# A change to a kernel

A Trainium2 kernel in raw Bass. Each change is traced through the code before it is run; then its result is given, and at the end why.

## The inputs

From the reference program:

~~~python
D_MODEL = 1024
BATCH = 1
SEQ = 512
DEPTH = 1
HEAD_DIM = 64
SB_HEADS = 8
SA_HEADS = 8
SA_KV_HEADS = 2
IDX_HEADS = 8
IDX_DIM = 32
TOPK_MAX = 256
Q_BLOCK = 128
D_FF = 4 * D_MODEL
EPS = 1e-6
SB_W = SB_HEADS * HEAD_DIM
SA_QW = SA_HEADS * HEAD_DIM
SA_KVW = SA_KV_HEADS * HEAD_DIM
IDX_QW = IDX_HEADS * IDX_DIM
SPLIT_SIZES = (SB_W, SB_W, SB_W, SA_QW, SA_KVW, SA_KVW, IDX_QW, IDX_DIM, IDX_HEADS, D_MODEL, D_MODEL)
PROJ_W = SB_W * 3 + SA_QW + 2 * SA_KVW + IDX_QW + IDX_DIM + IDX_HEADS + 2 * D_MODEL
kernel_name = "hybrid_stickbreak_dsa_gated_block"
_drawn_inputs = setup_inputs
def setup_inputs(seed: int = 0) -> dict:
    key = jax.random.key(seed)
    ks = jax.random.split(key, 16)
    L = DEPTH
    def nrm(k, shape, fan_in):
        return jax.random.normal(k, shape, jnp.float32) * (fan_in ** -0.5)
    def gain(k, shape):
        return 1.0 + 0.02 * jax.random.normal(k, shape, jnp.float32)
    return {
        "x": jax.random.normal(ks[0], (BATCH, SEQ, D_MODEL), jnp.float32),
        "norm_mix": gain(ks[1], (L, D_MODEL)),
        "w_in": nrm(ks[2], (L, D_MODEL, PROJ_W), D_MODEL),
        "q_norm_sb": gain(ks[3], (L, HEAD_DIM)),
        "k_norm_sb": gain(ks[4], (L, HEAD_DIM)),
        "q_norm_sa": gain(ks[5], (L, HEAD_DIM)),
        "k_norm_sa": gain(ks[6], (L, HEAD_DIM)),
        "w_branch_sb": nrm(ks[7], (L, SB_W, D_MODEL), SB_W),
        "w_branch_sa": nrm(ks[8], (L, SA_QW, D_MODEL), SA_QW),
        "w_out": nrm(ks[9], (L, D_MODEL, D_MODEL), D_MODEL),
        "norm_mlp": gain(ks[10], (L, D_MODEL)),
        "w_ff1": nrm(ks[11], (L, D_MODEL, D_FF), D_MODEL),
        "w_ff2": nrm(ks[12], (L, D_FF, D_MODEL), D_FF),
    }
def setup_inputs(seed=0):
    import zlib
    import numpy as np
    out = dict(_drawn_inputs(seed))
    spreads = {}
    factors = {'q_norm_sb': 8.0, 'k_norm_sb': 8.0, 'q_norm_sa': 8.0, 'k_norm_sa': 8.0, 'norm_mlp': 3.367}
    for name, (base, spread) in spreads.items():
        noise = np.random.default_rng([zlib.crc32(name.encode()), seed]).standard_normal(out[name].shape)
        drawn = base * np.exp(spread * noise) if base else spread * noise
        out[name] = __import__('jax').numpy.asarray(drawn.astype(out[name].dtype))
    for name, factor in factors.items():
        out[name] = (out[name] * factor).astype(out[name].dtype)
    return out
~~~

## The kernel

This version passes the check below. Parts that the changes do not touch are left out, as marked.

~~~python
from contextlib import ExitStack
import concourse.bass as bass
from concourse import mybir
ALU = mybir.AluOpType
ACT = mybir.ActivationFunctionType
AX = mybir.AxisListType
F32 = mybir.dt.float32
F32R = mybir.dt.float32r
I32 = mybir.dt.int32
BF16 = mybir.dt.bfloat16
P = 128
S = 512
D = 1024
FF = 4 * D
TB = S // P
KD = D // P
HD = 64
SBH = 8
SAH, SAKV = 8, 2
GQ = SAH // SAKV
IXH, IXD = 8, 32
TOPK = min(256, S // 4)
EPS = 1e-6
MASKED = -1e30
TAKEN = -3e38
C_QSB, C_KSB, C_VSB, C_QSA, C_KVI = 0, 512, 1024, 1536, 2048
C_KW = 2560
C_GATE = 2600
RAW, CUT, SLAB = 4, 2, 2048
GROUPS = [C_KVI, C_QSB, C_KSB, C_QSA, C_VSB]
KVI, QSB, KSB, QSA, VSB = range(5)
SL_PROJ = 0
SL_GATE = SL_PROJ + 2 * len(GROUPS)
SL_BR = SL_GATE + 8
SL_OUT = SL_BR + 4
SL_FF = SL_OUT + 4
FG = 4
SL_END = SL_FF + 8 * FG
ZCOL = [0, 512, 1024, 896]
ZW = 1280
WARM = (8, 13)
def block_kernel(nc, x, norm_mix, w_in, q_norm_sb, k_norm_sb, q_norm_sa, k_norm_sa,
                 w_branch_sb, w_branch_sa, w_out, norm_mlp, w_ff1, w_ff2, out):
    ctx = ExitStack()
    with ctx:
        def sb(name, shape, dt, where=ctx):
            return where.enter_context(nc.sbuf_tensor(name, shape, dt))
        def sem(name):
            return ctx.enter_context(nc.semaphore(name))
        raw = sb("raw", [P, RAW, SLAB], F32)
        cut_hi = sb("cut_hi", [P, CUT, SLAB], F32R)
        cut_lo = sb("cut_lo", [P, CUT, SLAB], F32R)
        a_hi = sb("a_hi", [P, KD, S], F32R)
        a_lo = sb("a_lo", [P, KD, S], F32R)
        gates = sb("gates", [P, 16, S], F32)
        qz_sb = sb("qz_sb", [P, SBH, S], F32)
# ... lines 57 to 97 left out
        def slot(j, n=1):
            return gates[:, j:j + n, :].rearrange("p a b -> p (a b)")
        x_tok = gates[:, 0:8, :].rearrange("p (m a) b -> p m (a b)", m=TB)
        xres = x_tok
        SQ = 8
        def rows_t(u):
            return slot((10 if u < 8 else 12) + u % 2)
# ... lines 105 to 107 left out
        qixT = [slot(3), slot(4)]
        kw_sb = slot(6)
        kz_ix = gates[:, 12:16, :]
# ... lines 111 to 114 left out
        MOFF = [0, 128, 384, 768]
        topmask = [topm[:, MOFF[b]:MOFF[b] + (b + 1) * P] for b in range(TB)]
# ... lines 117 to 122 left out
        ps = ctx.enter_context(nc.psum_tensor("ps", [P, 8 * S], F32))
        def bank(j, a=0, b=S):
            return ps[:, j * S + a:j * S + b]
# ... lines 126 to 129 left out
        hi_done, lo_done, half_done = sem("hi_done"), sem("lo_done"), sem("half_done")
# ... lines 131 to 136 left out
        proj_done, sq_done, ss_done, hr_done = sem("proj_done"), sem("sq_done"), sem("ss_done"), sem("hr_done")
        proj_out, tr_done, tr_out = sem("proj_out"), sem("tr_done"), sem("tr_out")
        kix_done, kix_out, kix_rep, wT_done, w_ready = sem("kix_done"), sem("kix_out"), sem("kix_rep"), sem("wT_done"), sem("w_ready")
        rel_done, relu_done, score_done, causal_done, mask_ready, kix_zero, q_zero = sem("rel_done"), sem("relu_done"), sem("score_done"), sem("causal_done"), sem("mask_ready"), sem("kix_zero"), sem("q_zero")
# ... lines 141 to 153 left out
        def rows(w, r0, nk, c0, nc_):
            return w[r0:r0 + nk * P, c0:c0 + nc_].rearrange("(k p) c -> p k c", p=P)
        x_d = x[0]
        win, wsb, wsa, wout, wf1, wf2 = w_in[0], w_branch_sb[0], w_branch_sa[0], w_out[0], w_ff1[0], w_ff2[0]
        def slab_source(i):
# ... lines 159 to 163 left out
            if i < SL_OUT:
# ... lines 165 to 168 left out
                return [(64 * g, 64, 4, wsa[256 * g:256 * g + 256, c0:c0 + 512].rearrange("(r d) c -> d r c", d=HD))
                        for g in range(SAKV)]
            if i < SL_FF:
                n, half = divmod(i - SL_OUT, 2)
                return [(0, P, 4, rows(wout, half * 512, 4, n * 512, 512))]
            g, j = divmod(i - SL_FF, 8)
            if j < 4:
                return [(0, P, 8, rows(wf1, 0, 8, 1024 * g + 256 * j, 256))]
            n, half = divmod(j - 4, 2)
            return [(0, P, 4, rows(wf2, 1024 * g + half * 512, 4, n * 512, 512))]
        def slab_arrived(i):
            n = sum(len(slab_source(j)) for j in range(i % RAW, i + 1, RAW))
            return raw_in[i % RAW], 16 * n
        def slab_used(i):
            if i < SL_GATE:
                g, half = divmod(i - SL_PROJ, 2)
                return (proj_done, 4 * g + 4) if half or g == 0 else (half_done, g)
            if i < SL_BR:
                return gate_done, 2 * (i - SL_GATE) + 2
            if i < SL_OUT:
                return br_done, 4 * (i - SL_BR) + 4
            if i < SL_FF:
                n, half = divmod(i - SL_OUT, 2)
                return (wo_done, 4 * n + 4) if half or n == 1 else (half_done, len(GROUPS))
            g, j = divmod(i - SL_FF, 8)
            if j < 4:
                return f1_done, 8 * g + 2 * j + 2
            n, half = divmod(j - 4, 2)
            return (f2_done, 8 * g + 4 * n + 4) if half else (half_done, len(GROUPS) + 2 * g + n + 1)
        def cut_slot(i, part, k, nk):
            w = SLAB // nk
            slab = part[:, i % CUT, :]
            if i == SL_FF:
                slab = cut3_hi if part is cut_hi else cut3_lo
            return slab[:, k * w:(k + 1) * w]
        def act_cut(i):
            nc.scalar.wait_ge(*slab_arrived(i))
            if i >= CUT and i != SL_FF:
                nc.scalar.wait_ge(*slab_used(i - CUT))
            nc.scalar.activation(cut_slot(i, cut_hi, 0, 1), raw[:, i % RAW, :], ACT.Copy).then_inc(hi_done, 1)
        def dve_cut(i):
            nc.vector.wait_ge(hi_done, i + 1)
            nc.vector.tensor_tensor(cut_slot(i, cut_lo, 0, 1), raw[:, i % RAW, :], cut_slot(i, cut_hi, 0, 1).bitcast(F32),
                                    ALU.subtract).then_inc(lo_done, 1)
        def stationary_weights(i, k, nk, col, dst, rhs_hi, rhs_lo, start, stop):
            w_hi = cut_slot(i, cut_hi, k, nk)[:, col:col + P]
            w_lo = cut_slot(i, cut_lo, k, nk)[:, col:col + P]
            nc.tensor.matmul(dst, w_hi, rhs_hi, start=start, stop=False)
            nc.tensor.matmul(dst, w_hi, rhs_lo, start=False, stop=False)
            return nc.tensor.matmul(dst, w_lo, rhs_hi, start=False, stop=stop)
        def moving_weights(i, k, dst, l_hi, l_lo, start, stop):
            w_hi, w_lo = cut_slot(i, cut_hi, k, 4), cut_slot(i, cut_lo, k, 4)
            nc.tensor.matmul(dst, l_hi, w_hi, start=start, stop=False)
            nc.tensor.matmul(dst, l_hi, w_lo, start=False, stop=False)
            return nc.tensor.matmul(dst, l_lo, w_hi, start=False, stop=stop)
        def sa_head(n):
            r, g = divmod(n % 8, SAKV)
            return GQ * g + r
        block = ctx.enter_context(nc.Block())
        @block.sync
        def _(sp):
            def load(i):
                if i >= RAW:
                    sp.wait_ge(lo_done, i - RAW + 1)
                for p0, np_, nk, src in slab_source(i):
                    dst = raw[p0:p0 + np_, i % RAW, :].rearrange("p (k c) -> p k c", k=nk)
                    sp.dma_start(dst, src).then_inc(raw_in[i % RAW], 16)
            sp.dma_start(x_tok[:, 0, :], x_d[0:P, :]).then_inc(x_in[0], 16)
            sp.dma_start(gain_rows[0:8, :], norm_mix[0].rearrange("(a b) -> a b", b=P)).then_inc(gains_in, 16)
# ... lines 238 to 251 left out
            for q in range(4):
                sp.dma_start(kz_ix[32 * q:32 * q + 32, q, :], kw_sb[0:IXD, :]).then_inc(kix_rep, 16)
            for i in range(6, SL_OUT + 4):
                load(i)
# ... lines 256 to 266 left out
        def _(pool):
            count = [0]
            def link(ins):
                count[0] += 1
                ins.then_inc(pool_self, 1)
                pool.wait_ge(pool_self, count[0])
            pool.memset(minus_half[:, :], -0.5)
            link(pool.memset(ident[:, :], 0.0))
            pool.affine_select(out=ident[:, :], in_=ident[:, :], compare_op=ALU.not_equal, fill=1.0, base=0,
                               pattern=[[-1, P]], channel_multiplier=1).then_inc(ident_done, 1)
            pool.memset(const_f[:, 0, :], -1.0)
            pool.memset(const_f[:, 1, :], -1.0)
            link(pool.memset(const_f[:, 2, :], 0.0))
            pool.affine_select(out=const_f[:, 0, :], in_=const_f[:, 0, :], compare_op=ALU.is_ge, fill=0.0, base=0,
                               pattern=[[-1, P]], channel_multiplier=1)
            pool.affine_select(out=const_f[:, 2, :], in_=const_f[:, 2, :], compare_op=ALU.is_gt, fill=MASKED, base=0,
                               pattern=[[1, P]], channel_multiplier=-1).then_inc(const_made, 1)
            def rows_rsqrt(m):
                pool.wait_ge(row_sq, m + 1)
                link(pool.tensor_scalar(row_ms[:, m:m + 1], row_ss[:, m:m + 1], 1.0 / D, EPS, ALU.mult, ALU.add))
                pool.tensor_tensor(row_r[:, m:m + 1], row_ms[:, m:m + 1], minus_half[:, 0:1],
                                   ALU.pow).then_inc(row_ready, 1)
            for m in range(TB):
                rows_rsqrt(m)
            n_norm = 0
            for g in range(4):
                if g == QSB:
                    for b in range(1, TB):
                        pool.wait_ge(score_done, 8 * b)
                        diag = topmask[b][:, b * P:(b + 1) * P]
                        pool.affine_select(out=diag, in_=diag, compare_op=ALU.is_ge, fill=MASKED, base=0,
                                           pattern=[[-1, P]], channel_multiplier=1).then_inc(causal_done, 1)
                nh = 2 if g == KVI else 8
                for m in range(TB):
                    if g == KVI and m == 2:
                        pool.memset(kz_ix, 0.0).then_inc(kix_zero, 1)
                        pool.memset(kz_sa[:, :, :], 0.0).then_inc(q_zero, 1)
                    pool.wait_ge(ss_done, n_norm + 1)
                    j = n_norm % 2
                    link(pool.tensor_scalar(head_ms[:, j, 0:nh], head_ss[:, j, 0:nh], 1.0 / HD, EPS, ALU.mult, ALU.add))
                    pool.tensor_tensor(head_r[:, j, 0:nh], head_ms[:, j, 0:nh], minus_half[:, 0:nh],
                                       ALU.pow).then_inc(hr_done, 1)
                    n_norm += 1
                if g == KVI:
                    pool.memset(qz_sb[:, :, :], 0.0).then_inc(q_zero, 1)
                if g == QSB:
                    link(pool.iota(dist_i, pattern=[[-1, S]], base=S - P, channel_multiplier=1))
                    pool.tensor_copy(dist[:, :], dist_i).then_inc(dist_done, 1)
                    link(pool.memset(topmask[0], 0.0))
                    pool.affine_select(out=topmask[0], in_=topmask[0], compare_op=ALU.is_ge, fill=MASKED, base=0,
                                       pattern=[[-1, P]], channel_multiplier=1).then_inc(mask0, 1)
            pool.wait_ge(z_done, 8)
            for n in range(32):
# ... lines 320 to 323 left out
                if n % 8 == 0:
                    if b:
                        pool.wait_ge(mask_ready, b)
                    link(pool.tensor_scalar(bias, dist[:, (3 - b) * P:S], -0.5, None, ALU.mult))
                    pool.tensor_tensor(bias, bias, topmask[b], ALU.add).then_inc(bias_done, 1)
                else:
                    pool.wait_ge(bias_done, n)
                    pool.tensor_scalar(bias, sa_bias[(n - 1) % 4][:, 0:w], 2.0 ** (sa_head(n - 1) - sa_head(n)), None,
                                       ALU.mult).then_inc(bias_done, 1)
            for f in range(8):
# ... lines 334 to 337 left out
            for c in range(FF // P):
                pool.wait_ge(f1_hi, c + 1)
                pool.tensor_tensor(a_lo[:, c % KD, :], ff_sq[c % 2], a_hi[:, c % KD, :].bitcast(F32),
                                   ALU.subtract).then_inc(f1_cut, 1)
        @block.scalar
        def _(act):
            A = nc.scalar.activation
            def norm_square(m, src, junk):
                A(junk, src, ACT.Square, accum_out=row_ss[:, m:m + 1]).then_inc(row_sq, 1)
            def norm_hi(u, dst):
                m, hf = divmod(u % 8, 2)
                act.wait_ge(nt_gained, u + 1)
                A(dst[:, 4 * hf:4 * hf + 4, m * P:(m + 1) * P],
                  rows_t(u).rearrange("p (a b) -> p a b", a=4), ACT.Copy).then_inc(nt_hi, 1)
            nc.scalar.preload_act_table_set("natural_log_exp_and_others")
            for m in range(TB):
# ... lines 354 to 357 left out
                if m == 0:
                    act.wait_ge(gain_t, 1)
                    A(gain[:, :], bank(7, 0, 20), ACT.Copy).then_inc(gain_ready, 1)
                    norm_hi(0, a_hi)
                    norm_hi(1, a_hi)
# ... lines 363 to 370 left out
            for j in (16, 18):
                A(gain[:, j:j + 1], gain[:, j:j + 1], ACT.Copy, scale=HD ** -0.5).then_inc(gain_ready, 1)
            act.wait_ge(kw_in, 16)
            A(kw_hi, kw_raw, ACT.Copy).then_inc(kw_hi_done, 1)
            def square(n):
                g, m = divmod(n, TB)
                act.wait_ge(proj_done, n + 1)
                if n >= 1:
                    act.wait_ge(ss_done, n)
                w = P if g == KVI else S
                A(slot(2)[:, 0:w], bank(m, 0, w), ACT.Square).then_inc(sq_done, 1)
            def turned(n):
# ... lines 383 to 385 left out
                if g == KVI:
# ... lines 387 to 389 left out
                    A(qixT[0][:, t], bank(b, P, 2 * P), ACT.Copy)
                    A(qixT[1][:, t], bank(b, 2 * P, 3 * P), ACT.Copy).then_inc(tr_out, 1)
                elif g == QSB:
                    for q in range(2):
                        p = slice(64 * q, 64 * q + 64)
                        ins = A(qz_sb[p, q::2, t], bank(b)[p, :].rearrange("p (a b) -> p a b", a=4), ACT.Copy,
                                scale=gain[p, 16:17])
                    ins.then_inc(tr_out, 1)
                else:
                    dst, gj = {KSB: (kT_sb, 17), QSA: (qT_sa, 18)}[g]
                    A(dst[:, :, t], bank(b).rearrange("p (a b) -> p a b", a=4), ACT.Copy,
                      scale=gain[:, gj:gj + 1]).then_inc(tr_out, 1)
            for g in range(5):
                if g == KVI:
                    for m in range(3):
                        square(m)
                else:
                    if g == QSB:
                        act.wait_ge(gain_ready, 3)
                        act.wait_ge(q_zero, 1)
                    if g == KSB:
                        act.wait_ge(q_zero, 2)
                    for m in range(TB):
                        turned(4 * (g - 1) + m)
                if g != QSB:
                    act_cut(2 * g + 2)
                if g == QSB:
                    act.wait_ge(wT_done, 1)
                    A(w_tok[:, :, :], bank(7, 0, TB * IXH).rearrange("p (a b) -> p a b", a=TB), ACT.Copy,
                      scale=IXH ** -0.5).then_inc(w_ready, 1)
                    for u in range(24):
                        w = (u // 8 + 2) * P
                        act.wait_ge(rel_done, u + 1)
                        if u >= 2:
                            act.wait_ge(score_done, u - 1)
                        A(rel[u % 2][:, 0:w], bank(6 + u % 2, 0, w), ACT.Relu, scale=IXD ** -0.5).then_inc(relu_done, 1)
                        if u == 7:
                            act_cut(2 * g + 2)
                if g < 4:
                    for m in range(3 if g == KVI else 0, TB):
                        square(4 * g + m)
                act_cut(2 * g + 3)
            def zset(h):
                return ps[:, 3 * (h % 2) * S:3 * (h % 2) * S + ZW]
            def log_part(h):
                act.wait_ge(z_done, h + 1)
                if h >= 2:
                    act.wait_ge(tri_done, h - 1)
                buf = lg[:, h % 2, :]
                A(buf, zset(h), ACT.Abs).then_inc(act_self, 1)
                act.wait_ge(act_self, 2 * h + 1)
                A(buf, buf, ACT.Exp, scale=-1.0).then_inc(act_self, 1)
                act.wait_ge(act_self, 2 * h + 2)
                A(buf, buf, ACT.Ln, bias=1.0).then_inc(ln_done, 1)
            def gate_out(f):
                act.wait_ge(gate_done, f + 1)
                A(gates[:, f, :], bank(7), ACT.Exp, scale=-1.0).then_inc(gate_exp, 1)
            glns = [0]
            def gate_sigmoid(f):
                act.wait_ge(gate_exp, f + 1)
                A(gates[:, f, :], gates[:, f, :], ACT.Ln, bias=1.0).then_inc(gate_ln, 1)
                glns[0] += 1
                act.wait_ge(gate_ln, glns[0])
                A(gates[:, f, :], gates[:, f, :], ACT.Exp, scale=-1.0).then_inc(gsb_ready if f < 8 else gsa_ready, 1)
            log_part(0)
            for h in range(SBH):
                if h % 2 == 0 and h:
                    act_cut(SL_GATE + 1 + h // 2)
                if h < 7:
                    log_part(h + 1)
# ... lines 460 to 464 left out
            for n in range(32 + 2):
                if n < 32:
                    w, j = (n // 8 + 1) * P, n % 4
                    act.wait_ge(smax_done, n + 1)
                    A(sa_s[j][:, 0:w], sa_s[j][:, 0:w], ACT.Exp, bias=snmax[:, j:j + 1], scale=-1.0,
                      accum_out=sum_p[:, j:j + 1]).then_inc(p_done, 1)
                if n >= 2:
                    q = n - 2
                    b, u = q // 8, q // 4
                    act.wait_ge(pt_done, q + 1)
                    if u >= 2:
                        act.wait_ge(pv_done, u - 1)
                    A(pT[u % 2][:, q % 2, 0:b + 1, q % 4 // 2, :],
                      bank(2 + q % 2, 0, (b + 1) * P).rearrange("p (a b) -> p a b", b=P), ACT.Copy).then_inc(pt_out, 1)
                    if q % 4 == 3 and q < 31:
                        gate_out(8 + q // 4)
                if n % 8 == 4 and n < 32:
                    act_cut(SL_GATE + 5 + n // 8)
                if n % 4 == 1 and n < 32:
                    gate_sigmoid(n // 4)
                if n % 4 == 3 and n >= 7:
                    gate_sigmoid(7 + n // 4)
            act.wait_ge(pv_done, 8)
            act.wait_ge(pt_out, 32)
            act.wait_ge(osb_out, 4)
            for c in range(8):
                if c == 4:
                    act.wait_ge(osa_out, 8)
                A(b_hi[:, c, :], (oT_sb if c < 4 else qT_sa)[:, c % 4, :], ACT.Copy).then_inc(o_hi, 1)
            gate_out(15)
            gate_sigmoid(15)
            act_cut(SL_BR + 1)
            for q in range(4):
                if q < 4:
                    act_cut(SL_BR + 2 + q)
                if q % 2:
                    for j in range(4):
                        f = 4 * (q // 2) + j
                        act.wait_ge(mg_sum, f + 1)
                        A(a_hi[:, f, :], gates[:, f, :], ACT.Copy).then_inc(mg_hi, 1)
            act_cut(SL_OUT + 2)
            act_cut(SL_OUT + 3)
            act_cut(SL_FF)
            for m in range(TB + 1):
                if m < TB:
# ... lines 510 to 516 left out
            def ff1_hidden(c):
                act.wait_ge(f1_done, c + 1)
                A(ff_relu[c % 2], bank(6 + c % 2), ACT.Relu).then_inc(f1_relu, 1)
                act.wait_ge(f1_sq, c + 1)
                A(a_hi[:, c % KD, :], ff_sq[c % 2], ACT.Copy).then_inc(f1_hi, 1)
            for g in range(FG):
                for j in range(8):
# ... lines 524 to 530 left out
        def _(dve):
            count = [0]
            def link(ins):
                count[0] += 1
                ins.then_inc(dve_self, 1)
                dve.wait_ge(dve_self, count[0])
            V = nc.vector
# ... lines 538 to 543 left out
            def norm_scale(m, dst, src):
                dve.wait_ge(row_ready, m + 1)
                V.tensor_scalar(dst, src, row_r[:, m:m + 1], None, ALU.mult).then_inc(row_scaled, 1)
            def norm_gain(u, g0):
                hf = u % 2
                dve.wait_ge(nt_done, u + 1)
                if u >= 2:
                    dve.wait_ge(nt_cut, u - 1)
                V.tensor_tensor(rows_t(u).rearrange("p (a b) -> p a b", a=4),
                                bank(4 + u % 2).rearrange("p (a b) -> p a b", a=4),
                                gain[:, g0 + 4 * hf:g0 + 4 * hf + 4].unsqueeze(2).to_broadcast([P, 4, P]),
                                ALU.mult).then_inc(nt_gained, 1)
            def norm_lo(u, hi, lo):
                m, hf = divmod(u % 8, 2)
                at = (slice(None), slice(4 * hf, 4 * hf + 4), slice(m * P, (m + 1) * P))
                dve.wait_ge(nt_hi, u + 1)
                V.tensor_tensor(lo[at], rows_t(u).rearrange("p (a b) -> p a b", a=4), hi[at].bitcast(F32),
                                ALU.subtract).then_inc(nt_cut, 1)
            def norm_block(m, g0, hi, lo):
                for u in (2 * m, 2 * m + 1):
                    norm_gain(u, g0)
                for u in (2 * m, 2 * m + 1):
                    norm_lo(u, hi, lo)
# ... lines 567 to 576 left out
            dve.wait_ge(kw_hi_done, 1)
            V.tensor_tensor(kw_lo, kw_raw, kw_hi.bitcast(F32), ALU.subtract).then_inc(kw_cut, 1)
            def topk_steps():
                for b in range(1, TB):
                    dve.wait_ge(causal_done, b)
                    for r in range(TOPK // 8):
                        link(V.max(best8[:, :], topmask[b]))
                        link(V.match_replace(out=topmask[b], in_to_replace=best8[:, :], in_values=topmask[b],
                                             imm_value=TAKEN))
                        yield
                    V.tensor_scalar(topmask[b], topmask[b], TAKEN * 0.5, MASKED, ALU.is_gt, ALU.mult).then_inc(mask_ready, 1)
                    yield
            steps = topk_steps()
            def topk(n):
                for _ in range(n):
                    next(steps, None)
            def head_sums(n):
                g, m = divmod(n, TB)
                nh = 2 if g == KVI else 8
                dve.wait_ge(sq_done, n + 1)
                if n >= 2:
                    dve.wait_ge(hr_done, n - 1)
                V.tensor_reduce(head_ss[:, n % 2, 0:nh], slot(2)[:, 0:nh * HD].rearrange("p (h d) -> p h d", d=HD),
                                AX.X, ALU.add).then_inc(ss_done, 1)
            def head_scaled(n):
                g, m = divmod(n, TB)
                nh = 2 if g == KVI else 8
                if n >= 2:
                    dve.wait_ge(tr_done, n - 1)
                dve.wait_ge(hr_done, n + 1)
                r = head_r[:, n % 2, 0:nh]
                if g == KVI:
                    V.tensor_copy(v_sa[:, m, :], bank(m, P, 2 * P))
                    V.tensor_copy(tok[n % 2][:, P:3 * P], bank(m, 2 * P, 4 * P))
                if g == QSA:
                    V.tensor_tensor(tok[n % 2].rearrange("p (r g d) -> p g r d", g=2, d=HD),
                                    bank(m).rearrange("p (g r d) -> p g r d", g=2, d=HD),
                                    r.rearrange("p (g r) -> p g r", g=2).unsqueeze(3).to_broadcast([P, 2, 4, HD]),
                                    ALU.mult).then_inc(proj_out, 1)
                else:
                    V.tensor_tensor(tok[n % 2][:, 0:nh * HD].rearrange("p (h d) -> p h d", d=HD),
                                    bank(m, 0, nh * HD).rearrange("p (h d) -> p h d", d=HD),
                                    r.unsqueeze(2).to_broadcast([P, nh, HD]), ALU.mult).then_inc(proj_out, 1)
            for g in range(5):
                if g == KVI:
                    head_sums(0)
                    head_scaled(0)
                    head_sums(1)
                    head_scaled(1)
                    head_sums(2)
                if g != QSB:
                    dve_cut(2 * g + 2)
                if g == QSB:
                    dve.wait_ge(w_ready, 1)
                    for u in range(24):
                        b, h = u // 8 + 1, u % 8
                        dve.wait_ge(relu_done, u + 1)
                        src, wgt = rel[u % 2][:, 0:(b + 1) * P], w_tok[:, b, h:h + 1]
                        if h == 0:
                            V.tensor_scalar(topmask[b], src, wgt, None, ALU.mult).then_inc(score_done, 1)
                        else:
                            dve.wait_ge(score_done, u)
                            V.scalar_tensor_tensor(out=topmask[b], in0=src, scalar=wgt, in1=topmask[b],
                                                   op0=ALU.mult, op1=ALU.add).then_inc(score_done, 1)
                        if u == 7:
                            dve_cut(2 * g + 2)
                if g < 4:
                    if g == KVI:
                        dve.wait_ge(kix_done, 1)
                        V.tensor_copy(kw_sb[0:40, :], bank(6)[0:40, :]).then_inc(kix_out, 1)
                    for m in range(2 if g == KVI else 0, TB):
                        if g != KVI or m == 3:
                            head_sums(4 * g + m)
                        if g >= KSB:
                            topk(1)
                        head_scaled(4 * g + m)
                else:
                    for m in range(TB):
                        dve.wait_ge(proj_done, 16 + m + 1)
                        V.tensor_copy(v_sb[:, m, :], bank(m)).then_inc(proj_out, 1)
                        topk(1)
                dve_cut(2 * g + 3)
                if g in (KSB, QSA):
                    topk(4)
            def zset(h):
                return ps[:, 3 * (h % 2) * S:3 * (h % 2) * S + ZW]
            def softplus(h):
                buf = lg[:, h % 2, :]
                dve.wait_ge(ln_done, h + 1)
                link(V.scalar_tensor_tensor(out=buf, in0=zset(h), scalar=0.0, in1=buf, op0=ALU.max, op1=ALU.add))
                if h >= 1:
                    dve.wait_ge(tri_done, h)
                link(V.tensor_copy(sp_hi[:, :], buf))
                V.tensor_tensor(sp_lo[:, :], buf, sp_hi[:, :].bitcast(F32), ALU.subtract).then_inc(sp_done, 1)
            def sa_values_out(u):
                b, rp = divmod(u, 2)
                dve.wait_ge(pv_done, u + 1)
                V.tensor_copy(qT_sa[:, 2 * rp:2 * rp + 2, b * P:(b + 1) * P],
                              bank(4 + u % 2, 0, 2 * P).rearrange("p (a b) -> p a b", a=2)).then_inc(osa_out, 1)
            def sa_logits(n):
                w, j = (n // 8 + 1) * P, n % 4
                dve.wait_ge(s_done, n + 1)
                dve.wait_ge(bias_done, n + 1)
                dve.wait_ge(tri_done, 7 if n < 2 else 8)
                if n >= 4:
                    dve.wait_ge(pt_done, n - 3)
                V.tensor_tensor_reduce(out=sa_s[j][:, 0:w], in0=bank(n % 2, 0, w), in1=sa_bias[j][:, 0:w],
                                       scale=-1.0, scalar=3.0e38, op0=ALU.add, op1=ALU.min,
                                       accum_out=snmax[:, j:j + 1]).then_inc(smax_done, 1)
            def pair_out(c):
                dve.wait_ge(av_done, c + 1)
                V.tensor_copy(oT_sb[:, c, :], bank(6)).then_inc(osb_out, 1)
            for h in range(SBH):
                softplus(h)
                if h % 2 == 0 and h:
                    dve_cut(SL_GATE + 1 + h // 2)
                topk(2 if h == 0 else 3)
                if h % 2 == 0 and h:
                    pair_out(h // 2 - 1)
            sa_logits(0)
            sa_logits(1)
            pair_out(3)
            for n in range(2, 32 + 2):
                if n < 32:
                    sa_logits(n)
                q = n - 2
                w, j = (q // 8 + 1) * P, q % 4
                dve.wait_ge(p_done, q + 1)
                link(V.reciprocal(rcp_l[:, j:j + 1], sum_p[:, j:j + 1]))
                V.tensor_scalar(sa_s[j][:, 0:w], sa_s[j][:, 0:w], rcp_l[:, j:j + 1], None, ALU.mult).then_inc(pn_done, 1)
                topk(0 if n < 8 else 1 if n < 20 else 60)
                if n % 8 == 5 and n < 32:
                    dve_cut(SL_GATE + 5 + n // 8)
                if n >= 8 and n % 4 == 0:
                    sa_values_out(n // 4 - 2)
            sa_values_out(7)
            for c in range(8):
                dve.wait_ge(o_hi, c + 1)
                V.tensor_tensor(b_lo[:, c, :], (oT_sb if c < 4 else qT_sa)[:, c % 4, :],
                                b_hi[:, c, :].bitcast(F32), ALU.subtract).then_inc(o_cut, 1)
            dve_cut(SL_BR + 1)
            for q in range(4):
                dve_cut(SL_BR + 2 + q)
                dve.wait_ge(*((gsb_ready, 8) if q % 2 == 0 else (gsa_ready, 4 * (q // 2) + 4)))
                for j in range(4):
                    f = 8 * (q % 2) + 4 * (q // 2) + j
                    dve.wait_ge(br_done, 4 * q + j + 1)
                    V.tensor_tensor(gates[:, f, :], bank(4 * (q % 2) + j), gates[:, f, :], ALU.mult).then_inc(br_out, 1)
                if q % 2:
                    for j in range(4):
                        f = 4 * (q // 2) + j
                        dve.wait_ge(mg_hi, f + 1)
                        V.tensor_tensor(a_lo[:, f, :], gates[:, f, :], a_hi[:, f, :].bitcast(F32),
                                        ALU.subtract).then_inc(mg_cut, 1)
            dve.wait_ge(x2_in, 16)
            def add_to_x(n, m):
                part = xres[:, m, n * 512:(n + 1) * 512]
                return V.tensor_tensor(part, bank(m), part, ALU.add)
            dve_cut(SL_OUT + 2)
            for m in range(TB):
                dve.wait_ge(wo_done, m + 1)
                add_to_x(0, m).then_inc(wo_out, 1)
            dve_cut(SL_OUT + 3)
            dve_cut(SL_FF)
            for m in range(TB + 1):
                if m < TB:
# ... lines 743 to 748 left out
            def ff1_square(c):
                dve.wait_ge(f1_relu, c + 1)
                if c >= 2:
                    dve.wait_ge(f1_cut, c - 1)
                V.scalar_tensor_tensor(out=ff_sq[c % 2], in0=bank(6 + c % 2), scalar=0.0, in1=ff_relu[c % 2],
                                       op0=ALU.max, op1=ALU.mult).then_inc(f1_sq, 1)
            for g in range(FG):
                for j in range(8):
# ... lines 757 to 765 left out
                    if i + 2 < SL_END:
                        dve_cut(i + 2)
        @block.tensor
        def _(pe):
            T = nc.tensor
            def norm_turn(m, src):
                pe.wait_ge(row_scaled, m + 1)
                for hf in range(2):
                    u = 2 * m + hf
                    if u >= 2:
                        pe.wait_ge(nt_gained, u - 1)
                    for k in range(4):
                        t = T.transpose(bank(4 + u % 2, k * P, (k + 1) * P),
                                        src[:, (4 * hf + k) * P:(4 * hf + k + 1) * P], ident[:, :])
                    t.then_inc(nt_done, 1)
            def keep_warm(n):
                for _ in range(n):
                    T.matmul(bank(6), ident_b, cold_b[:, :], start=True, stop=True)
            pe.wait_ge(const_cut, 1)
            keep_warm(WARM[0])
            pe.wait_ge(ident_done, 1)
            pe.wait_ge(gains_in, 96)
            T.transpose(bank(7, 0, 20), gain_rows[:, :], ident[0:20, 0:20]).then_inc(gain_t, 1)
            def slab_ready(i):
                pe.wait_ge(lo_done, i + 1)
            def project_part(g, half, m):
                for k in range(4):
                    kk, t = 4 * half + k, slice(m * P, (m + 1) * P)
                    mm = moving_weights(SL_PROJ + 2 * g + half, k, bank(m), a_hi[:, kk, t], a_lo[:, kk, t],
                                        start=(kk == 0), stop=(kk == 7))
                return mm
            def project(g, half):
                slab_ready(SL_PROJ + 2 * g + half)
                for m in range(TB):
                    if half == 0:
                        pe.wait_ge(proj_out, 4 * (g - 1) + m + 1)
                    mm = project_part(g, half, m)
                    if half == 1:
                        mm.then_inc(proj_done, 1)
                    elif m == TB - 1:
                        mm.then_inc(half_done, 1)
                    if half == 0:
                        turn(4 * (g - 1) + m)
            def turn(n):
                g, m = divmod(n, TB)
                pe.wait_ge(proj_out, n + 1)
                if n >= 2:
                    pe.wait_ge(tr_out, n - 1)
                for k in range(3 if g == KVI else 4):
                    t = T.transpose(bank(4 + n % 2, k * P, (k + 1) * P), tok[n % 2][:, k * P:(k + 1) * P], ident[:, :])
                t.then_inc(tr_done, 1)
            norm_turn(0, x_tok[:, 0, :])
            keep_warm(WARM[1])
            norm_turn(1, x_tok[:, 1, :])
            for m in range(TB):
                pe.wait_ge(nt_cut, 2 * m + 2)
                if m == 0:
                    slab_ready(0)
                project_part(KVI, 0, m)
                if m == 0:
                    slab_ready(1)
                if m == 1:
                    norm_turn(2, x_tok[:, 2, :])
                project_part(KVI, 1, m).then_inc(proj_done, 1)
                if m == 1:
                    norm_turn(3, x_tok[:, 3, :])
            pe.wait_ge(kw_cut, 1)
            for k in range(KD):
                T.matmul(bank(6)[0:40, :], kw_hi[:, k, :], a_hi[:, k, :], start=(k == 0), stop=False)
                T.matmul(bank(6)[0:40, :], kw_hi[:, k, :], a_lo[:, k, :], start=False, stop=False)
                mm = T.matmul(bank(6)[0:40, :], kw_lo[:, k, :], a_hi[:, k, :], start=False, stop=(k == KD - 1))
            mm.then_inc(kix_done, 1)
            def indexer():
                pe.wait_ge(kix_out, 1)
                for m in range(TB):
                    t = T.transpose(bank(7, m * IXH, (m + 1) * IXH), kw_sb[32:40, m * P:(m + 1) * P], ident[32:40, 32:40])
                t.then_inc(wT_done, 1)
                pe.wait_ge(tr_out, 4)
                pe.wait_ge(kix_rep, 64)
                pe.wait_ge(w_ready, 1)
                for u in range(24):
                    b, h = u // 8 + 1, u % 8
                    if u >= 2:
                        pe.wait_ge(relu_done, u - 1)
                    T.matmul(bank(6 + u % 2, 0, (b + 1) * P), qixT[h // 4][:, b * P:(b + 1) * P],
                             kz_ix[:, h % 4, 0:(b + 1) * P], start=True, stop=True).then_inc(rel_done, 1)
            for g in range(1, 5):
                project(g, 0)
                if g == QSB:
                    indexer()
                project(g, 1)
            def zt(h, i, t0=None):
                t0 = i if t0 is None else t0
                a = 3 * (h % 2) * S + ZCOL[i]
                return ps[:, a + (t0 - i) * P:a + (4 - i) * P]
            def logits(h):
                c = h // 2
                if h >= 2:
                    pe.wait_ge(a_done, h - 1)
                for i in range(4):
                    T.matmul(zt(h, i), kT_sb[:, c, i * P:(i + 1) * P], qz_sb[:, h, i * P:S],
                             start=(i != 3), stop=False, skip_group_check=True)
                    mm = T.matmul(zt(h, i)[:, 0:P], ident_b, mask_b, start=False, stop=False, skip_group_check=True)
                mm.then_inc(z_done, 1)
            def sum_later(h):
                pe.wait_ge(sp_done, h + 1)
                for i in range(4):
                    for j in range(i, 4):
                        a = ZCOL[j]
                        if j == 3:
                            mm = T.matmul(zt(h, i, j), tri_f if i == j else ones_f, lg[:, h % 2, a:a + P],
                                          start=False, stop=True, skip_group_check=True)
                            continue
                        for part in (sp_hi, sp_lo):
                            mm = T.matmul(zt(h, i, j), tri_r if i == j else ones_r, part[:, a:a + (4 - j) * P],
                                          start=False, stop=False, skip_group_check=True)
                mm.then_inc(tri_done, 1)
            def weighted_values(c):
                pe.wait_ge(a_done, 2 * c + 2)
                if c >= 1:
                    pe.wait_ge(osb_out, c)
                for i in range(4):
                    for h in (2 * c, 2 * c + 1):
                        p0 = 64 * (h % 2)
                        mm = T.matmul(bank(6, i * P, S)[p0:p0 + 64, :], v_sb[:, i, h * HD:(h + 1) * HD],
                                      weights[h % 2][:, ZCOL[i]:ZCOL[i] + (4 - i) * P], start=(i == 0), stop=(i == 3),
                                      skip_group_check=True)
                mm.then_inc(av_done, 1)
            def gate(f, k0=0, k1=KD):
                i = SL_GATE + f // 2
                if k0 == 0:
                    slab_ready(i)
                    if f >= 1:
                        pe.wait_ge(gate_exp, f)
                for k in range(k0, k1):
                    mm = stationary_weights(i, k, KD, (f % 2) * P, bank(7), a_hi[:, k, :], a_lo[:, k, :],
                                            start=(k == 0), stop=(k == KD - 1))
                if k1 == KD:
                    mm.then_inc(gate_done, 1)
            def sa_scores(n):
                b = n // 8
                r, g = divmod(n % 8, SAKV)
                if n >= 2:
                    pe.wait_ge(smax_done, n - 1)
                T.matmul(bank(n % 2, 0, (b + 1) * P), qT_sa[:, r, b * P:(b + 1) * P],
                         kz_sa[:, g, 0:(b + 1) * P], start=True, stop=True).then_inc(s_done, 1)
            pe.wait_ge(const_cut, 1)
            pe.wait_ge(tr_out, 16)
            pe.wait_ge(proj_out, 20)
            pe.wait_ge(score_done, 24)
            logits(0)
            for h in range(SBH):
# ... lines 918 to 928 left out
            def sa_turn(n):
                b = n // 8
                pe.wait_ge(pn_done, n + 1)
                if n >= 2:
                    pe.wait_ge(pt_out, n - 1)
                for i in range(b + 1):
                    t = T.transpose(bank(2 + n % 2, i * P, (i + 1) * P), sa_s[n % 4][:, i * P:(i + 1) * P], ident[:, :])
                t.then_inc(pt_done, 1)
            def sa_values(u):
                b = u // 2
                pe.wait_ge(pt_out, 4 * u + 4)
                if u >= 2:
                    pe.wait_ge(osa_out, u - 1)
                for i in range(b + 1):
                    for g in range(SAKV):
                        mm = T.matmul(bank(4 + u % 2, 0, 2 * P)[64 * g:64 * g + 64, :], v_sa[:, i, 64 * g:64 * g + 64],
                                      pT[u % 2][:, g, i], start=(i == 0), stop=(i == b))
                mm.then_inc(pv_done, 1)
# ... lines 947 to 959 left out
            for q in range(4):
                i = SL_BR + q
                slab_ready(i)
                for j in range(4):
# ... lines 964 to 973 left out
                    mm.then_inc(br_done, 1)
            def out_part(n, half, m):
                for k in range(4):
                    kk, t = 4 * half + k, slice(m * P, (m + 1) * P)
                    if n == 0 and m == 0:
                        pe.wait_ge(mg_cut, kk + 1)
                    mm = moving_weights(SL_OUT + 2 * n + half, k, bank(m), a_hi[:, kk, t], a_lo[:, kk, t],
                                        start=(kk == 0), stop=(kk == 7))
                return mm
# ... lines 983 to 1001 left out
            def ff1_part(c, t0, t1):
                for k in range(KD):
                    mm = stationary_weights(SL_FF + 8 * (c // 8) + c % 8 // 2, k, KD, (c % 2) * P,
                                            bank(6 + c % 2, t0, t1), b_hi[:, k, t0:t1], b_lo[:, k, t0:t1],
                                            start=(k == 0), stop=(k == KD - 1))
                return mm
# ... lines 1008 to 1043 left out
_INS = ["x", "norm_mix", "w_in", "q_norm_sb", "k_norm_sb", "q_norm_sa", "k_norm_sa",
        "w_branch_sb", "w_branch_sa", "w_out", "norm_mlp", "w_ff1", "w_ff2"]
_OUTS = [((1, S, D), "float32")]
def kernel(**inputs):
# ... lines 1048 to 1053 left out
    for name in _INS:
        a = _np.ascontiguousarray(inputs[name])
        arrays[f"in_{name}_dram"] = a
        args.append(nc.dram_tensor(f"in_{name}_dram", a.shape, _mybir.dt.from_np(a.dtype), kind="ExternalInput").ap())
    for i, (shape, dtype) in enumerate(_OUTS):
        dt = _mybir.dt.from_np(_np.dtype(dtype))
        args.append(nc.dram_tensor(f"out_{i}_dram", shape, dt, kind="ExternalOutput").ap())
# ... lines 1061 to 1065 left out
~~~

## The check

Each version is built for the chip and then run in the instruction-level simulator with its race detector on. The run must end, and the outputs must be finite and agree with the reference within bounds. A version can fail by a data race, a semaphore race, a deadlock, NaN or inf, wrong values, a read of memory that it has not written, or a refusal by the build. The simulator fills memory that was never written with NaN and refuses most reads of bytes that still belong to an earlier tile.

## Change 1, to the kernel above

~~~diff
--- before.py
+++ after.py
@@ -38,7 +38,7 @@
 SL_END = SL_FF + 8 * FG
 ZCOL = [0, 512, 1024, 896]
 ZW = 1280
-WARM = (8, 13)
+WARM = (8, 27)
 def block_kernel(nc, x, norm_mix, w_in, q_norm_sb, k_norm_sb, q_norm_sa, k_norm_sa,
                  w_branch_sb, w_branch_sa, w_out, norm_mlp, w_ff1, w_ff2, out):
     ctx = ExitStack()
@@ -201,15 +201,22 @@
             if i == SL_FF:
                 slab = cut3_hi if part is cut_hi else cut3_lo
             return slab[:, k * w:(k + 1) * w]
-        def act_cut(i):
-            nc.scalar.wait_ge(*slab_arrived(i))
-            if i >= CUT and i != SL_FF:
-                nc.scalar.wait_ge(*slab_used(i - CUT))
-            nc.scalar.activation(cut_slot(i, cut_hi, 0, 1), raw[:, i % RAW, :], ACT.Copy).then_inc(hi_done, 1)
-        def dve_cut(i):
+        def act_cut(i, part=0, parts=1):
+            if part == 0:
+                nc.scalar.wait_ge(*slab_arrived(i))
+                if i >= CUT and i != SL_FF:
+                    nc.scalar.wait_ge(*slab_used(i - CUT))
+            w = SLAB // parts
+            cut = nc.scalar.activation(cut_slot(i, cut_hi, part, parts), raw[:, i % RAW, part * w:(part + 1) * w], ACT.Copy)
+            if part == parts - 1:
+                cut.then_inc(hi_done, 1)
+        def dve_cut(i, part=0, parts=1):
             nc.vector.wait_ge(hi_done, i + 1)
-            nc.vector.tensor_tensor(cut_slot(i, cut_lo, 0, 1), raw[:, i % RAW, :], cut_slot(i, cut_hi, 0, 1).bitcast(F32),
-                                    ALU.subtract).then_inc(lo_done, 1)
+            w = SLAB // parts
+            cut = nc.vector.tensor_tensor(cut_slot(i, cut_lo, part, parts), raw[:, i % RAW, part * w:(part + 1) * w],
+                                          cut_slot(i, cut_hi, part, parts).bitcast(F32), ALU.subtract)
+            if part == parts - 1:
+                cut.then_inc(lo_done, 1)
         def stationary_weights(i, k, nk, col, dst, rhs_hi, rhs_lo, start, stop):
             w_hi = cut_slot(i, cut_hi, k, nk)[:, col:col + P]
             w_lo = cut_slot(i, cut_lo, k, nk)[:, col:col + P]
@@ -290,17 +297,16 @@
                 rows_rsqrt(m)
             n_norm = 0
             for g in range(4):
-                if g == QSB:
-                    for b in range(1, TB):
-                        pool.wait_ge(score_done, 8 * b)
-                        diag = topmask[b][:, b * P:(b + 1) * P]
-                        pool.affine_select(out=diag, in_=diag, compare_op=ALU.is_ge, fill=MASKED, base=0,
-                                           pattern=[[-1, P]], channel_multiplier=1).then_inc(causal_done, 1)
                 nh = 2 if g == KVI else 8
                 for m in range(TB):
                     if g == KVI and m == 2:
                         pool.memset(kz_ix, 0.0).then_inc(kix_zero, 1)
                         pool.memset(kz_sa[:, :, :], 0.0).then_inc(q_zero, 1)
+                    if g == QSB and m:
+                        pool.wait_ge(score_done, 8 * m)
+                        diag = topmask[m][:, m * P:(m + 1) * P]
+                        pool.affine_select(out=diag, in_=diag, compare_op=ALU.is_ge, fill=MASKED, base=0,
+                                           pattern=[[-1, P]], channel_multiplier=1).then_inc(causal_done, 1)
                     pool.wait_ge(ss_done, n_norm + 1)
                     j = n_norm % 2
                     link(pool.tensor_scalar(head_ms[:, j, 0:nh], head_ss[:, j, 0:nh], 1.0 / HD, EPS, ALU.mult, ALU.add))
@@ -423,10 +429,12 @@
                         if u >= 2:
                             act.wait_ge(score_done, u - 1)
                         A(rel[u % 2][:, 0:w], bank(6 + u % 2, 0, w), ACT.Relu, scale=IXD ** -0.5).then_inc(relu_done, 1)
-                        if u == 7:
+                        if u == 1:
                             act_cut(2 * g + 2)
+                        if u % 6 == 5 and u < 18:
+                            square(4 * g + u // 6)
                 if g < 4:
-                    for m in range(3 if g == KVI else 0, TB):
+                    for m in range(3 if g in (KVI, QSB) else 0, TB):
                         square(4 * g + m)
                 act_cut(2 * g + 3)
             def zset(h):
@@ -478,8 +486,8 @@
                       bank(2 + q % 2, 0, (b + 1) * P).rearrange("p (a b) -> p a b", b=P), ACT.Copy).then_inc(pt_out, 1)
                     if q % 4 == 3 and q < 31:
                         gate_out(8 + q // 4)
-                if n % 8 == 4 and n < 32:
-                    act_cut(SL_GATE + 5 + n // 8)
+                if n % 8 in (2, 4) and n < 32:
+                    act_cut(SL_GATE + 5 + n // 8, n % 8 // 2 - 1, 2)
                 if n % 4 == 1 and n < 32:
                     gate_sigmoid(n // 4)
                 if n % 4 == 3 and n >= 7:
@@ -638,14 +646,18 @@
                             dve.wait_ge(score_done, u)
                             V.scalar_tensor_tensor(out=topmask[b], in0=src, scalar=wgt, in1=topmask[b],
                                                    op0=ALU.mult, op1=ALU.add).then_inc(score_done, 1)
-                        if u == 7:
+                        if u == 1:
                             dve_cut(2 * g + 2)
+                        if u % 6 == 5 and u < 18:
+                            head_sums(4 * g + u // 6)
+                            if u < 12:
+                                head_scaled(4 * g + u // 6)
                 if g < 4:
                     if g == KVI:
                         dve.wait_ge(kix_done, 1)
                         V.tensor_copy(kw_sb[0:40, :], bank(6)[0:40, :]).then_inc(kix_out, 1)
-                    for m in range(2 if g == KVI else 0, TB):
-                        if g != KVI or m == 3:
+                    for m in range(2 if g in (KVI, QSB) else 0, TB):
+                        if g > QSB or m == 3:
                             head_sums(4 * g + m)
                         if g >= KSB:
                             topk(1)
@@ -705,8 +717,8 @@
                 link(V.reciprocal(rcp_l[:, j:j + 1], sum_p[:, j:j + 1]))
                 V.tensor_scalar(sa_s[j][:, 0:w], sa_s[j][:, 0:w], rcp_l[:, j:j + 1], None, ALU.mult).then_inc(pn_done, 1)
                 topk(0 if n < 8 else 1 if n < 20 else 60)
-                if n % 8 == 5 and n < 32:
-                    dve_cut(SL_GATE + 5 + n // 8)
+                if n % 8 in (5, 6) and n < 32:
+                    dve_cut(SL_GATE + 5 + n // 8, n % 8 - 5, 2)
                 if n >= 8 and n % 4 == 0:
                     sa_values_out(n // 4 - 2)
             sa_values_out(7)
@@ -788,11 +800,14 @@
             T.transpose(bank(7, 0, 20), gain_rows[:, :], ident[0:20, 0:20]).then_inc(gain_t, 1)
             def slab_ready(i):
                 pe.wait_ge(lo_done, i + 1)
-            def project_part(g, half, m):
+            def project_part(g, half, m, between=None):
                 for k in range(4):
                     kk, t = 4 * half + k, slice(m * P, (m + 1) * P)
                     mm = moving_weights(SL_PROJ + 2 * g + half, k, bank(m), a_hi[:, kk, t], a_lo[:, kk, t],
                                         start=(kk == 0), stop=(kk == 7))
+                    if between is not None and k < 3:
+                        between(2 * k)
+                        between(2 * k + 1)
                 return mm
             def project(g, half):
                 slab_ready(SL_PROJ + 2 * g + half)
@@ -835,7 +850,7 @@
                 T.matmul(bank(6)[0:40, :], kw_hi[:, k, :], a_lo[:, k, :], start=False, stop=False)
                 mm = T.matmul(bank(6)[0:40, :], kw_lo[:, k, :], a_hi[:, k, :], start=False, stop=(k == KD - 1))
             mm.then_inc(kix_done, 1)
-            def indexer():
+            def index_weights():
                 pe.wait_ge(kix_out, 1)
                 for m in range(TB):
                     t = T.transpose(bank(7, m * IXH, (m + 1) * IXH), kw_sb[32:40, m * P:(m + 1) * P], ident[32:40, 32:40])
@@ -843,17 +858,21 @@
                 pe.wait_ge(tr_out, 4)
                 pe.wait_ge(kix_rep, 64)
                 pe.wait_ge(w_ready, 1)
-                for u in range(24):
-                    b, h = u // 8 + 1, u % 8
-                    if u >= 2:
-                        pe.wait_ge(relu_done, u - 1)
-                    T.matmul(bank(6 + u % 2, 0, (b + 1) * P), qixT[h // 4][:, b * P:(b + 1) * P],
-                             kz_ix[:, h % 4, 0:(b + 1) * P], start=True, stop=True).then_inc(rel_done, 1)
+            def index_logits(u):
+                b, h = u // 8 + 1, u % 8
+                if u >= 2:
+                    pe.wait_ge(relu_done, u - 1)
+                T.matmul(bank(6 + u % 2, 0, (b + 1) * P), qixT[h // 4][:, b * P:(b + 1) * P],
+                         kz_ix[:, h % 4, 0:(b + 1) * P], start=True, stop=True).then_inc(rel_done, 1)
             for g in range(1, 5):
                 project(g, 0)
                 if g == QSB:
-                    indexer()
-                project(g, 1)
+                    index_weights()
+                    slab_ready(3)
+                    for m in range(TB):
+                        project_part(g, 1, m, lambda o: index_logits(6 * m + o)).then_inc(proj_done, 1)
+                else:
+                    project(g, 1)
             def zt(h, i, t0=None):
                 t0 = i if t0 is None else t0
                 a = 3 * (h % 2) * S + ZCOL[i]
~~~

### Trace

1. Hunks in order.
- `WARM` goes from (8, 13) to (8, 27): PE matmuls into bank 6.
- `act_cut`/`dve_cut` gain `part, parts`: `raw`, `cut_hi`, `cut_lo`, `hi_done`, `lo_done`.
- Pool: the three `affine_select`s on `topmask[1..3]` move into the QSB `m` loop: `score_done`, `causal_done`.
- ACT QSB: cut of slab 4 at u=1 rather than 7; `square(4..6)` at u=5, 11, 17: banks 0-2, `slot(2)`, `sq_done`.
- ACT attention loop: slabs 15-18 cut in halves at n%8 = 2 and 4.
- DVE QSB: `dve_cut(4)` at u=1; `head_sums(4..6)` and `head_scaled(4..5)` inside the loop.
- DVE attention loop: halves at n%8 = 5 and 6.
- PE: `project_part` takes `between`; `indexer` is split, and its 24 logits interleave with the second half of the QSB projection.

2. `keep_warm(27)`: each matmul is `start=True, stop=True` on bank 6 with no wait. Bank 6 is next used by the `kw_hi` group, on the same queue and opening with `start=(k == 0)`. MATMULs start and complete in program order, as the Trainium skill's TensorE page says. Only time is added.

3. PE logit count. `if between is not None and k < 3` calls `between(2k)` and `between(2k+1)`, so o = 0..5. With `6 * m + o`: m=0 gives u=0..5, m=1 gives 6..11, m=3 gives 18..23. All 24 are issued, in order. The lambda is called inside its own iteration, so the late binding of `m` is harmless. The value returned is the k=3 matmul, so `proj_done` takes 5, 6, 7, 8 when bank m has closed.

4. Does the interleaving break accumulation? The open group is in bank m (0-3); logits go to banks 6 and 7. A `first_mm` clears only its own 2 KiB bank, by the skill's PSUM page, so bank m's has_written bits survive. Slab 3 is ready through `slab_ready(3)`, lo_done >= 4, supplied by `dve_cut(3)` at the end of KVI, ahead of the DVE's QSB work.

5. First trip, possible cycle among PE, ACT, DVE and Pool. Logits 0 and 1 run freely; logits 2..5 need relu_done 1..4. ACT at u=1 runs `act_cut(4)`, which waits for `slab_used(2)` = (half_done, 1), posted by `project(1, 0)` at m=3. DVE at u=1 then sees hi_done 5. Slab 4's load is in left-out lines, but `range(6, SL_OUT + 4)` follows the `kix_rep` DMAs that PE has already waited for, so the load of 4 is placed earlier; its own wait is lo_done >= 1.

6. u=5. ACT issues Relu 5, then `square(4)` waits proj_done >= 5 and ss_done >= 4. PE after logit 5 has only its k=3 matmuls before proj_done 5, so it needs nothing from ACT. ss_done 4 came from `head_sums(3)`. DVE posts score_done 6, then `head_sums(4)` waits sq_done 5 and hr_done 3 and posts ss_done 5. `head_scaled(4)` waits tr_done >= 3 (`turn(2)`, done in `project(1, 0)`) and hr_done >= 5. Does Pool block here? At QSB m=0, `if g == QSB and m` is false, so Pool waits only ss_done 5 and posts hr_done 5. No cycle. PE meanwhile runs logit 6 on relu_done 5 and logit 7 on relu_done 6.

7. Middle trip, u=11. Pool at m=1 first waits score_done >= 8, posted at u=7, then ss_done 6 from `head_sums(5)`. `head_scaled(5)` waits tr_done 4, from `turn(3)`, and hr_done 6. ACT's `square(5)` waits proj_done 6, behind logit 11 on relu_done 10: reachable.

8. u=17. `square(6)` waits proj_done 7 and ss_done 6; `head_sums(6)` waits hr_done 5. `head_scaled(6)` would need tr_done 5, which `turn(4)` posts only in `project(2, 0)`, after logit 23. A wait there would hang, but `if u < 12` leaves it out. After the loop `range(2, TB)` gives `head_scaled(6)`, then `head_sums(7)` by `m == 3`, then `head_scaled(7)`. Each n is handled once, in order.

9. Tail. ACT's `range(3, TB)` gives `square(7)` with proj_done 8; `act_cut(5)` waits `slab_used(3)` = proj_done 8. PE enters `project(2, 0)` with lo_done 5 and proj_out 5, both posted inside the loop; `turn(4)` gives tr_done 5, releasing `head_scaled(6)`. Pool m=2 needs score_done 16 (u=15) and m=3 needs 24 (u=23), both before the matching ss_done. `turn(6)` needs tr_out 5, which ACT posts in KSB after step 9's own waits, all met.

10. Buffer reuse. `slot(2)`: each `square(n)` waits ss_done n, the reader of the previous content. `tok[0]`: `head_scaled(4)` follows tr_done 3. `head_ss[n%2]` follows hr_done n-1. `head_r[0]` for n=6 is written after ss_done 7, with its reader `head_scaled(4)` many waited instructions earlier on the DVE. Bank 0: ACT's square is finished before DVE reads (sq_done), and PE rewrites it only after proj_out 5. Pool's select on `topmask[m]` at score_done 8m meets DVE scores only for b > m, in separate columns by `MOFF`; `topk` still waits causal_done b.

11. Could `rel` or `tok` share bytes with `slot(2)` or each other? That now matters, since squares and scaled heads overlap the relus. The definitions of `rel` and `tok` are left out (the kernel is partly left out); the verdict cannot rest on them. `qixT` (slots 3, 4), `kw_sb` (6) and `kz_ix` (12-15) are visibly clear of slot 2.

12. Split cuts. ACT: n%8=2 gives part 0, 4 gives part 1, w = 1024; slabs 15, 16, 17, 18 at n = 2/4, 10/12, 18/20, 26/28. The earlier wait on `slab_used`: slab 15 needs gate_done 8. The gates before 8 are consumed ahead of this loop, whose own `gate_out` starts at 8. Slab 16 at n=10 needs gate_done 10, already waited for by `gate_out(9)` at n=9; slab 17 needs 12, `gate_out(11)` at n=17; slab 18 needs 14, `gate_out(13)` at n=25. No new block.

13. Is part 0 covered by the one increment? ScalarE and VectorE queues are strict FIFO per the skill's PSUM page, and between the halves stand later instructions whose semaphores were waited upon by others (p_done, pn_done), so part 1's increment stands behind part 0. `dve_cut` waits hi_done i+1 in both halves. DVE at n=5 and 6, up to 29 and 30, all below 32.

14. Does the later lo_done starve PE? `gate(10)` waits lo_done 16 (DVE n=6) but also gate_exp 10 (ACT n=9), which needs smax_done 10 from DVE n=9. So lo_done 16 is already present. `gate(12)`: DVE n=14 against gate_exp 12 at ACT n=17. `gate(14)`: n=22 against n=25. Load 19 waits lo_done 16, after both reads of that raw slot.

15. Weighing: the riskiest new access is `head_scaled(4..5)` and the squares inside the score loop, closed by hr_done from the Pool's m=0 trip without a select and by `if u < 12`. No printed line yields a cycle, a race or a wrong index. What remains uncertain is the aliasing of `rel` and `tok` in unseen lines. The forecast is a pass.

Verdict before the run: it passes the check (chance of passing: 85 in 100).

### Result

The version passed the check.

## Why change 1 passed

A near version deadlocked:

~~~text
DeadlockException: Deadlock detected!
simulate(): machine quiescent with 44 timeline(s) still parked — deadlock:
  core 0 I-1526: parked on SemWait { wait: SyncWait { sync_type: semaphore, id: 135, ant_name: Some("hr_done"), wait_mode: sem_ge_imm, wait_value: Some(5), wait_reg: None }, receive_overhead_ns: 7 }
  core 0 I-256: parked on SemWait { wait: SyncWait { sync_type: semaphore, id: 146, ant_name: Some("score_done"), wait_mode: sem_ge_imm, wait_value: Some(8), wait_reg: None }, receive_overhead_ns: 8 }
[cut]
~~~

From that version to this one:

~~~diff
--- before.py
+++ after.py
@@ -298,10 +298,4 @@
             n_norm = 0
             for g in range(4):
-                if g == QSB:
-                    for b in range(1, TB):
-                        pool.wait_ge(score_done, 8 * b)
-                        diag = topmask[b][:, b * P:(b + 1) * P]
-                        pool.affine_select(out=diag, in_=diag, compare_op=ALU.is_ge, fill=MASKED, base=0,
-                                           pattern=[[-1, P]], channel_multiplier=1).then_inc(causal_done, 1)
                 nh = 2 if g == KVI else 8
                 for m in range(TB):
@@ -309,4 +303,9 @@
                         pool.memset(kz_ix, 0.0).then_inc(kix_zero, 1)
                         pool.memset(kz_sa[:, :, :], 0.0).then_inc(q_zero, 1)
+                    if g == QSB and m:
+                        pool.wait_ge(score_done, 8 * m)
+                        diag = topmask[m][:, m * P:(m + 1) * P]
+                        pool.affine_select(out=diag, in_=diag, compare_op=ALU.is_ge, fill=MASKED, base=0,
+                                           pattern=[[-1, P]], channel_multiplier=1).then_inc(causal_done, 1)
                     pool.wait_ge(ss_done, n_norm + 1)
                     j = n_norm % 2
~~~

The easiest break is a cycle between DVE and Pool in the QSB group. The DVE now runs `head_sums(4 * g + u // 6)` and, for u < 12, `head_scaled(4 * g + u // 6)` inside the score loop. At u=5 it has issued scores 0 to 5, so score_done can reach only 6. `head_scaled(4)` then needs `dve.wait_ge(hr_done, n + 1)`, that is 5, which only Pool posts.

The line that keeps this open is `if g == QSB and m:`. At m=0 Pool skips the select, waits only for ss_done 5 from `head_sums(4)`, and posts hr_done 5. At m=1 it waits for score_done 8, posted at u=7, before hr_done 6 is needed at u=11.

The near version kept the three selects ahead of the m loop, so Pool first ran `pool.wait_ge(score_done, 8 * b)` with b=1. The message shows both sides: I-256 parked on score_done at 8 and I-1526 parked on hr_done at 5. The message names no engine, but in the code I-1526 fits only the DVE's `head_scaled(4)`; the other wait for hr_done 5, in `head_sums(6)`, comes later on that queue.

The rule comes from the code and the message: each engine takes its waits in program order, so neither could reach its increment.

The trace in hindsight. Step 6 decided it, by asking whether Pool blocks at m=0 and finding that `if g == QSB and m` is false there; steps 7 and 9 carried the same count to score_done 8, 16 and 24, and step 8 rightly found that `if u < 12` keeps out a wait for tr_done 5. A version without that guard was not run. Step 11 left the aliasing of `rel` and `tok` open, resting on left-out definitions; the pass settles it for the simulator only. Step 13 took the order of the split halves from the FIFO rule; the pass agrees, but proves nothing about the chip. Step 5 placed the load of slab 4 by inference from left-out lines, and the run agrees.

To carry over. When per-group work moves inside an engine's loop, check that any helper engine it waits on is not itself parked, in program order, on a count that the loop reaches only later; compare the two counts at each trip.
